# A change to a kernel

A Trainium2 kernel in Tile. Each change is traced through the code before it is run; then its result is given, and at the end why.

## The inputs

From the reference program:

~~~python
D_MODEL = 1024
BATCH = 1
SEQ = 256
DEPTH = 2
N_MIXERS = 2
N_MLA_LAYERS = (DEPTH + 1) // 2
N_SB_LAYERS = DEPTH // 2
BLOCK_Q = 128
EPS = 1e-6
MLA_HEADS = 8
MLA_Q_LORA = 384
MLA_KV_LORA = 256
MLA_NOPE = 128
MLA_ROPE = 64
MLA_V = 128
ROPE_THETA = 10000.0
POS_OFFSET_MAX = 4096
SB_HEADS = 8
SB_HEAD_DIM = D_MODEL // SB_HEADS
MEM_LEN = 256
MEM_HEADS = 4
MEM_HEAD_DIM = 128
D_FF = 4 * D_MODEL
NEG_BIG = -1e30
N_A_LAYERS = DEPTH // 2
N_B_LAYERS = DEPTH - N_A_LAYERS
ALPHA = (2.0 * DEPTH) ** 0.25
BETA = (8.0 * DEPTH) ** -0.25
LN_EPS = 1e-5
NEG_INF = -1e30
RET_HEADS = 4
RET_QK_DIM = D_MODEL // RET_HEADS
RET_V_DIM = 2 * D_MODEL // RET_HEADS
RET_CHUNK = 128
RET_IN = 2 * RET_HEADS * RET_QK_DIM + 2 * RET_HEADS * RET_V_DIM
NSA_HEADS = 16
NSA_GROUPS = 4
NSA_REP = NSA_HEADS // NSA_GROUPS
NSA_HEAD_DIM = D_MODEL // NSA_HEADS
N_BRANCH = 3
CMP_STRIDE = 16
CMP_LEN = 2 * CMP_STRIDE
CMP_HIDDEN = 256
SLC_BLOCK = 64
SLC_TOPK = 16
WINDOW = 512
Q_BLOCK = 128
def setup_inputs(seed=0):
    out = dict(first_inputs(seed))
    for name, value in second_inputs(seed + 1).items():
        if name != "x":
            out[name + "_2"] = value
    return out
def setup_inputs(seed=0):
    import zlib
    import numpy as np
    out = dict(_drawn_inputs(seed))
    spreads = {}
    factors = {'norm_mix': 3.725,
     'norm_cross': 8.0,
     'norm_mem': 7.554,
     'mla_g_q': 8.0,
     'mla_g_kv': 5.909,
     'ada_b_2': 3.32,
     'kv_ada_b_2': 29.213,
     'cmp_pe_2': 8.0,
     'cmp_b1_2': 62.566}
    for name, (base, spread) in spreads.items():
        noise = np.random.default_rng([zlib.crc32(name.encode()), seed]).standard_normal(out[name].shape)
        drawn = base * np.exp(spread * noise) if base else spread * noise
        out[name] = jnp.asarray(drawn.astype(out[name].dtype))
    for name, factor in factors.items():
        out[name] = (out[name] * factor).astype(out[name].dtype)
    return out
~~~

## The kernel

This version passes the check below. Parts that the changes do not touch are left out, as marked.

~~~python
import math
from contextlib import ExitStack
import numpy as np
import concourse.bass as bass
from concourse import mybir
F32 = mybir.dt.float32
F32R = mybir.dt.float32r
F16 = mybir.dt.float16
I32 = mybir.dt.int32
U32 = mybir.dt.uint32
AF = mybir.ActivationFunctionType
ALU = mybir.AluOpType
AX = mybir.AxisListType
PSUM = bass.MemoryType.PSUM
P = 128
S = 256
D = 1024
KT = D // P
# ... lines 19 to 21 left out
ALPHA = 4.0 ** 0.25
TWO_PI = 2.0 * math.pi
# ... lines 24 to 27 left out
PART = 64
GROUP = 4
EARLY = 32
# ... lines 31 to 34 left out
STAGES = ("mla", "cross0", "mlp0", "sb", "cross1", "mlp1", "final", "ret", "peer0", "nsa", "peer1")
def _tiles(w, cols):
    k = w.shape[0] // P
    out = []
    for c in cols:
        t = w[:, c].reshape(k, P, P)
        out.append(t)
# ... lines 42 to 64 left out
def _consts():
# ... lines 66 to 80 left out
    cols, arrs, at = {}, [], 0
    for n, a in parts.items():
        cols[n] = (at, at + a.shape[1])
        at += a.shape[1]
        arrs.append(np.asarray(a, dtype=f))
    return np.ascontiguousarray(np.concatenate(arrs, axis=1)), cols
def _ret_tables():
# ... lines 88 to 90 left out
    ang = np.arange(S, dtype=f)[:, None] * theta[None, :]
    cos = np.cos(ang.astype(np.float64)).T
    sin = np.sin(ang.astype(np.float64)).T
# ... lines 94 to 96 left out
    for h in range(RET_H):
        full = []
        for k0, q0 in ((0, 0), (P, P)):
            k = k0 + np.arange(P)
            d = q[None, q0:] - k[:, None]
            full.append(np.where(d >= 0, np.exp(np.maximum(d, 0) * lg[h]), 0.0) * dk ** -0.5)
        dec.append(np.concatenate(full, axis=1))
    return np.ascontiguousarray(np.concatenate([cos, sin] + dec, axis=1).astype(f))
VEC = {}
def _rope_cols():
# ... lines 107 to 109 left out
    ph[:64] = 0.5 * math.pi
    ph[64:96] = math.pi
    return np.stack([np.tile(inv, 4), ph, ph / TWO_PI], axis=1).astype(f)
def _vectors(a):
    parts = [
        ("norm_mix", _feat(a["norm_mix"])), ("norm_cross", _feat(a["norm_cross"])),
        ("norm_mem", _feat(a["norm_mem"])), ("norm_mlp", _feat(a["norm_mlp"])),
        ("norm_final", _feat(a["norm_final"])), ("g_q", _feat(a["mla_g_q"])),
# ... lines 118 to 123 left out
    at = 0
    for n, v in parts:
        VEC[n] = (at, at + v.shape[1])
        at += v.shape[1]
    return np.ascontiguousarray(np.concatenate([v for _, v in parts], axis=1))
def pack(a):
# ... lines 130 to 132 left out
    o["pos"] = np.ascontiguousarray(np.broadcast_to(a["positions"], (P, S)))
    o["crow"] = np.ascontiguousarray(np.broadcast_to(a["c_2"], (P, D)))
    o["vec"] = _vectors(a)
# ... lines 136 to 144 left out
    for h in range(H_MLA):
        b = h * (P + ROPE)
        r = b + P
        blocks.append(_tiles(uq, [slice(b, b + P),
                                  np.concatenate([np.arange(r, r + ROPE), np.arange(r + half, r + ROPE),
                                                  np.arange(r, r + half)])]))
        blocks.append(_tiles(ukv, [slice(h * 2 * P, h * 2 * P + P)]))
# ... lines 152 to 156 left out
    o["sb_qk"] = _pack_t(wq, [slice(s * D + h * P, s * D + (h + 1) * P) for h in range(8) for s in range(2)])
    o["sb_v"] = _pack_v(wq[:, 2 * D:])
    o["sb_o"] = _pack_t(a["sb_w_o"][0], group=GROUP)
    for i in range(2):
        o[f"xa_q{i}"] = _pack_t(a["xa_w_q"][i])
        o[f"xa_k{i}"] = _pack_t(a["xa_w_kv"][i][:, :512], group=GROUP)
# ... lines 163 to 167 left out
    o["ret_v"] = _pack_v(wr[:, 2 * D:4 * D])
    o["ret_qk"] = _pack_t(wr, [slice(s * D + h * 256 + j * P, s * D + h * 256 + (j + 1) * P)
                               for h in range(RET_H) for s in range(2) for j in range(2)])
    o["ret_g"] = _pack_t(wr[:, 4 * D:])
# ... lines 172 to 180 left out
    gate = np.concatenate([wi[:, D:], np.zeros((D, P - 48), wi.dtype)], axis=1)
# ... lines 182 to 188 left out
    for i in range(2):
# ... lines 190 to 193 left out
        o[f"peer_u{i}"] = np.ascontiguousarray(u.transpose(1, 3, 2, 0).reshape(NK, P, D))
        o[f"peer_v{i}"] = np.ascontiguousarray(a["peer_v_2"][i].reshape(NK, NK, D))
    ada = np.concatenate([a["ada_w_2"][0].T, a["ada_w_2"][1].T, a["kv_ada_w_2"].T], axis=0)
    o["ada"] = np.ascontiguousarray(ada.reshape(112, P, D))
    return o
class Stream:
    def __init__(self, k, plan):
        self.k = k
        self.grans = [g for _, gs in plan for g in gs]
        self.names = [name for name, gs in plan for _ in gs]
        self.raw = {}
# ... lines 205 to 208 left out
        self.at = 0
        self.col = 0
    def start(self):
        while self.next_dma < min(RAW_BUFS, len(self.grans)):
# ... lines 213 to 216 left out
        raw = self.k.stream.tile([P, 1024], F32, name="raw", bufs=RAW_BUFS)
        self.k.nc.sync.dma_start(raw, self.grans[g])
        self.raw[g] = raw
        self.next_dma += 1
    def _conv(self):
        g = self.next_conv
        k = self.k
        raw = self.raw.pop(g)
# ... lines 225 to 234 left out
        self.rests.append(rest)
# ... lines 236 to 239 left out
    def ahead(self):
        self.rest()
        while self.next_conv < min(self.at + AHEAD, len(self.grans)):
# ... lines 243 to 245 left out
    def block(self, name, cols):
        if self.col + cols > 1024:
            self.skip()
        if self.col == 0:
            self.conv.pop(self.at - 1, None)
            self.k.tick()
            self.ahead()
            self.k.run_posts()
# ... lines 254 to 265 left out
class TileSum:
    def __init__(self, k, ps, n, start=True):
        self.k, self.ps, self.n, self.start = k, ps, n, start
    def square(self, i, src):
        sq = self.k.act.tile([P, S], F32, name="sq", bufs=2)
        self.k.nc.scalar.activation(sq, src, AF.Square)
        self.add(i, sq)
    def add(self, i, x):
        k = self.k
        mm = k.nc.tensor.matmul
        if i == 0:
            self.acc = x
        elif i < self.n - 1:
            prev = self.acc
            if i == 1:
                self.acc = k.act.tile([P, S], F32, name="acc", bufs=2)
# ... lines 282 to 288 stand in the diff
    def __init__(self, tc, aps, ctx):
        self.tc, self.nc, self.a, self.ctx = tc, tc.nc, aps, ctx
        self.defer = []
        self.posts = []
        self.bg = []
        self.pool_share = 4
    def tick(self):
        for g in list(self.bg):
            try:
                next(g)
            except StopIteration:
                self.bg.remove(g)
    def drain_bg(self):
        while self.bg:
            self.tick()
    def logexp(self):
        self.nc.scalar.preload_act_table_set("natural_log_exp_and_others")
    def post(self, f):
        self.posts.append(f)
    def run_posts(self):
        p, self.posts = self.posts, []
        for f in p:
            f()
    def later(self, f, tiles=1):
        self.defer.append([tiles, f])
# ... lines 314 to 322 stand in the diff
            f()
    def c(self, name):
        a, b = self.ccols[name]
        return self.const[:, a:b]
    def v(self, name, i):
        a, b = VEC[name]
        assert a + i < b
        return self.vec[:, a + i:a + i + 1]
    def mm3(self, ps, wh, wl, xh, xl, start, stop):
        mm = self.nc.tensor.matmul
# ... lines 333 to 339 stand in the diff
            banks.append(t)
        mm = self.nc.tensor.matmul
        done = 0
        if self.ws.at == 0:
# ... lines 344 to 349 stand in the diff
                done += 1
                if self.ws.at == 0 and done == 2:
                    self.ws._conv()
                    self.ws.rest()
            self.run_posts()
            for n in range(GROUP):
                wh, wl = self.ws.block(name, P)
                o = banks[n // 2][:, n % 2, :]
                kw = dict(skip_group_check=True)
# ... lines 359 to 365 stand in the diff
        self.run_posts()
        for n in range(first, nt):
            ps = (psum or self.ps).tile([P, S], F32, name=tag)
            d = self.due()
            for i in range(kt):
                wh, wl = self.ws.block(name, P)
                self.mm3(ps, wh, wl, xh[:, i, :], xl[:, i, :], i == 0, i == kt - 1)
            for f in d:
                f()
            evac(n, ps)
    def lin_v(self, name, xh, xl, kt, cg, evac):
        mm = self.nc.tensor.matmul
        self.run_posts()
        for g in range(cg):
            pt = []
            for b in range(2):
                ps = self.ps.tile([P, 512], F32, name="lin")
                pt.append(ps)
            d = self.due()
            for i in range(kt):
                wh, wl = self.ws.block(name, 512)
                for b in range(2):
                    t = slice(b * P, (b + 1) * P)
                    mm(pt[b], xh[:, i, t], wh, start=i == 0, stop=False)
                    mm(pt[b], xl[:, i, t], wh, start=False, stop=False)
                    mm(pt[b], xh[:, i, t], wl, start=False, stop=i == kt - 1)
            for f in d:
                f()
            for b in range(2):
                evac(g, b, pt[b])
    def split(self, h, l, src, scale=None):
        vec = self.nc.vector
        self.run_posts()
        if scale is None:
            self.nc.scalar.activation(h, src, AF.Copy)
            self.post(lambda: vec.tensor_tensor(l, src, h.bitcast(F32), op=ALU.subtract))
        else:
            self.nc.scalar.activation(h, src, AF.Copy, scale=scale)
            self.post(lambda: vec.scalar_tensor_tensor(l, src, scale, h.bitcast(F32), op0=ALU.mult, op1=ALU.subtract))
    def rstd(self, ps, n, eps, pool, name, width=S, out=None):
        nc = self.nc
        v = pool.tile([P, width], F32, name="meanc", bufs=1)
        nc.vector.tensor_scalar(v, ps, 1.0 / n, eps, op0=ALU.mult, op1=ALU.add)
        return self.rstd_of(v, pool, name, width, out)
    def rstd_of(self, v, pool, name, width=S, out=None):
        nc = self.nc
        y = pool.tile([P, width], F32, name="modt", bufs=2)
        t = pool.tile([P, width], F32, name="modt", bufs=2)
# ... lines 414 to 420 left out
    def setup(self):
        nc, ctx, tc = self.nc, self.ctx, self.tc
        cp = ctx.enter_context(tc.tile_pool(name="const", bufs=1))
        self.cp = cp
        self.stream = ctx.enter_context(tc.tile_pool(name="stream", bufs=1))
        self.xp = ctx.enter_context(tc.tile_pool(name="xres", bufs=1))
        arr, self.ccols = _consts()
        self.const = cp.tile([P, arr.shape[1]], F32, name="consts")
        self.vec = cp.tile([P, self.a["vec"].shape[1]], F32, name="vecs")
        self.X = self.xp.tile([P, KT, S], F32, name="X")
        self.mod = cp.tile([P, 112], F32, name="mod")
        self.ident = self.c("ident")
        self.ones = cp.tile([P, P], F32, name="onesm")
        nc.vector.memset(self.ones, 1.0)
    def early_load(self, u):
        x = lambda c0, c1: self.nc.sync.dma_start(self.X[:, c0:c1, :], self.a["xT"][:, c0:c1, :])
        if u == 0:
            self.nc.sync.dma_start(self.vec, self.a["vec"])
            x(0, 2)
        elif u == 1:
# ... lines 441 to 447 stand in the diff
        nc, cp = self.nc, self.cp
        self.iota8 = cp.tile([P, P, 8], F16, name="iota8")
        nc.vector.tensor_copy(self.iota8, self.c("iota").unsqueeze(2).to_broadcast([P, P, 8]))
    def open_ps(self):
# ... lines 452 to 473 stand in the diff
        c2 = float(np.float32(round(rest * 2 ** 21) / 2 ** 21))
# ... lines 475 to 495 stand in the diff
        for j in range(112 + 2):
            if j < 112:
                t = pool.tile([P, D], F32, name="adaw", bufs=3)
                nc.sync.dma_start(t, self.a["ada"][j])
                tiles[j] = t
            if j >= 2:
                t = tiles.pop(j - 2)
                nc.vector.tensor_tensor_reduce(out=t, in0=t, in1=crow, scale=1.0, scalar=0.0,
                                               op0=ALU.mult, op1=ALU.add, accum_out=self.mod[:, j - 2:j - 1])
            yield
            if j % 4:
                yield
        a, b = VEC["ada_b"][0], VEC["kv_ada_b"][1]
        nc.vector.tensor_tensor(self.mod, self.mod, self.vec[:, a:b], op=ALU.add)
        for c0 in (8, 32, 48 + 8, 48 + 32, 96 + 8):
            nc.vector.tensor_scalar(self.mod[:, c0:c0 + 8], self.mod[:, c0:c0 + 8], 1.0, None, op0=ALU.add)
# ... lines 512 to 528 stand in the diff
        def evac(n, ps):
            x = self.X[:, n, :]
            if scale is None:
                nc.vector.tensor_tensor(x, ps, x, op=ALU.add)
            else:
                t = self.act.tile([P, S], F32, name="modt", bufs=2)
                nc.vector.tensor_tensor(t, ps, scale, op=ALU.mult)
                nc.vector.tensor_tensor(x, t, x, op=ALU.add)
            if nxt is not None:
                self.norm_tile(nxt, n, x)
# ... lines 539 to 549 stand in the diff
        nc = self.nc
        s = pool.tile([P, 384], F32, name="ss", bufs=sb)
        mx = pool.tile([P, 2], F32, name="mx", bufs=5)
        sm = pool.tile([P, 2], F32, name="sm", bufs=5)
        cm = self.c("cmask")
# ... lines 555 to 579 left out
    def out_bank(self):
        self.run_posts()
# ... lines 582 to 584 left out
        mm = self.nc.tensor.matmul
# ... lines 586 to 589 left out
    class Pipe:
        def __init__(self, steps, lag):
            self.steps, self.lag, self.q = steps, list(lag) + [0], []
        def push(self, h):
            self.q.append([h, 0, None, 0])
            self.run()
        def run(self):
# ... lines 597 to 605 left out
        def drain(self):
            while self.q:
                self.run()
        def pre(self, every, head=lambda e: e):
            def f(i):
                if i % every == 0:
                    self.run()
                while any(head(e[0]) <= i for e in self.q):
                    self.run()
            return f
        def gen(self):
            while self.q:
                self.run()
                yield
    def mla(self):
# ... lines 621 to 627 stand in the diff
            krot = mp.tile([P, S], F32, name="krot")
            kpe = mp.tile([P, S], F32, name="kpe")
# ... lines 630 to 635 stand in the diff
                    self.norm_tile(cq, n, p)
                elif n < 5:
                    self.norm_tile(ckv, n - 3, p)
                    if n == 4:
                        rr["x"] = rs()
# ... lines 641 to 647 stand in the diff
                    r2 = self.act.tile([P, S], F32, name="mean", bufs=1)
                    nc.vector.tensor_mul(r2, r, r)
                    v = mp.tile([P, 2, S], F32, name="vqk")
                    for j, (st, m) in enumerate(((cq, QL), (ckv, KVL))):
                        nc.vector.scalar_tensor_tensor(v[:, j, :], st["ps"], 1.0 / m, r2, op0=ALU.mult, op1=ALU.mult)
# ... lines 653 to 655 left out
                        rr[key] = rqk[:, j * S:(j + 1) * S]
                        nc.vector.tensor_mul(rr[key], rr[key], r)
                    nc.vector.tensor_tensor(rqcs, rr["q"], self.cs, op=ALU.mult)
                    nc.vector.tensor_tensor(kpe, kpe, self.cs, op=ALU.mult)
# ... lines 660 to 668 stand in the diff
                if g == 0 and b == 0:
                    pk = self.ps.tile([P, S], F32, name="o", bufs=1)
                    nc.tensor.matmul(pk, self.c("dup"), kpe, start=True, stop=True)
                    nc.scalar.copy(krot, pk)
# ... lines 673 to 675 left out
                nc.scalar.activation(V[:, b, g * 512:(g + 1) * 512], p, AF.Copy, scale=rkcol[:, b:b + 1])
            self.mem_k(0, lat_norms)
            self.iota_table()
            self.bg.append(self.ada_gen())
# ... lines 680 to 682 left out
            oh = mp.tile([P, KT, S], F32R, name="oh")
            ol = mp.tile([P, KT, S], F32R, name="ol")
# ... lines 685 to 694 left out
            def out(h, pT):
                c = slice(h * P, (h + 1) * P)
                o = self.pv(pT, V[:, 0, c], V[:, 1, c])
                self.split(oh[:, h, :], ol[:, h, :], o)
            pipe = self.Pipe([lambda h, _: scores(*h), lambda h, s: self.soft_norm(*s), lambda h, s: tr(h, s),
                              lambda h, t: out(h[0], t)], (1, 1, 1))
            for h in range(H_MLA):
                dst = []
                for j in range(3):
                    t = mp.tile([P, S], F32, name=f"qk{j}", bufs=2)
                    dst.append(t)
                def evac_q(n, p):
                    nc.vector.tensor_tensor(dst[n], p, (rq, rqcs)[n], op=ALU.mult)
                def evac_k(n, p):
                    nc.vector.tensor_tensor(dst[2], p, rr["k"], op=ALU.mult)
                self.lin_t("mla_heads", cq["h"], cq["l"], 3, 2, evac_q)
                self.lin_t("mla_heads", ckv["h"], ckv["l"], 2, 1, evac_k)
                self.later(lambda h=h, dst=dst: pipe.push((h, dst)), 2)
            self.flush()
            self.bg.append(pipe.gen())
            self.mem_v(0)
            pipe.drain()
            self.nxt = self.norm_begin("norm_cross", 0)
            self.resid("mla_o", oh, ol, KT, self.nxt)
    def mem_load(self):
        self.memn = self.mempool.tile([P, KT, S], F32, name="memn")
        self.nc.sync.dma_start(self.memn, self.a["memT"])
    def mem_k(self, i, hook=None):
        nc = self.nc
        mp = self.mempool
        mk = self.memkv.tile([P, 4, S], F32, name="memk", bufs=2)
        if i == 0:
            st = self.norm_begin("norm_mem", 0, pool=mp, tag="m", bank="s")
            self.mk, self.mst, self.mem_r = [mk], [st], None
        else:
            st = {"h": mp.tile([P, KT, S], F32R, name="mh", bufs=1), "l": mp.tile([P, KT, S], F32R, name="ml", bufs=1)}
            self.mk.append(mk)
            self.mst.append(st)
# ... lines 733 to 745 stand in the diff
        for n in range(4):
            nc.gpsimd.tensor_tensor(mk[:, n, :], mk[:, n, :], self.mem_r, op=ALU.mult)
    def cols(self, r, dst):
        pt = self.ps.tile([P, 512], F32, name="t", bufs=1)
        for j in range(2):
            self.nc.tensor.transpose(pt[:, j * P:(j + 1) * P], r[:, j * P:(j + 1) * P], self.ident)
        self.nc.vector.tensor_copy(dst, pt.rearrange("p (j k) -> p j k", k=P)[:, :2, 0])
# ... lines 753 to 758 left out
    def cross(self, i):
        nc, tc = self.nc, self.tc
        st = self.nxt
        rs = self.late(st, D, "rs")
        mm = nc.tensor.matmul
        scale = P ** -0.5
        with tc.tile_pool(name="cross", bufs=1, reuse_waits="tile") as mp:
            oh = mp.tile([P, 4, S], F32R, name="coh")
            ol = mp.tile([P, 4, S], F32R, name="col")
# ... lines 768 to 794 left out
            def out(h, pT):
                o = self.out_bank()
                for m in range(2):
                    mm(o, self.mv[i][:, m, h * P:(h + 1) * P], pT[:, m * S:(m + 1) * S], start=m == 0, stop=m == 1)
                self.split(oh[:, h, :], ol[:, h, :], o)
            pipe = self.Pipe([lambda h, _: scores(*h), lambda h, s: norm(*s), lambda h, s: tr(h, s),
                              lambda h, t: out(h[0], t)], (1, 1, 1))
            def evac(n, p):
                q = mp.tile([P, S], F32, name="q", bufs=2)
                nc.vector.tensor_tensor(q, p, rs(), op=ALU.mult)
                self.later(lambda: pipe.push((n, q)))
            self.lin_t(f"xa_q{i}", st["h"], st["l"], KT, 4, evac)
            self.flush()
            if i == 0:
                self.bg.append(pipe.gen())
                self.mem_k(1)
                self.mem_v(1)
                pipe.drain()
            self.nxt = self.norm_begin("norm_mlp", i * KT)
            self.resid(f"xa_o{i}", oh, ol, 4, self.nxt, pre=pipe.pre(1, lambda e: e[0]))
    def mlp(self, i):
        nc, tc = self.nc, self.tc
        st = self.nxt
        rs = self.late(st, D, "rs")
        with tc.tile_pool(name="mlp", bufs=1, reuse_waits="tile") as mp:
            yh = mp.tile([P, 32, S], F32R, name="yh")
            yl = mp.tile([P, 32, S], F32R, name="yl")
            def evac(n, p):
# ... lines 823 to 828 left out
                if n == 1:
                    rs()
            self.lin_t(f"mlp_in{i}", st["h"], st["l"], KT, 32, evac)
            r2 = mp.tile([P, S], F32, name="r2")
            nc.vector.tensor_mul(r2, rs(), rs())
# ... lines 834 to 840 stand in the diff
        st = self.nxt
        rs = self.late(st, D, "rs")
        mm = nc.tensor.matmul
        scale = P ** -0.5
        with tc.tile_pool(name="sb", bufs=1, reuse_waits="tile") as mp:
            V = mp.tile([P, 2, D], F32, name="V")
            rcol = mp.tile([P, 2], F32, name="rcol")
            box = {}
            def evac_v(g, b, p):
                if "r" not in box:
                    box["r"] = rs()
                    self.cols(box["r"], rcol)
                nc.scalar.activation(V[:, b, g * 512:(g + 1) * 512], p, AF.Copy, scale=rcol[:, b:b + 1])
            self.lin_v("sb_v", st["h"], st["l"], KT, 2, evac_v)
            oh = mp.tile([P, KT, S], F32R, name="oh")
            ol = mp.tile([P, KT, S], F32R, name="ol")
# ... lines 857 to 873 left out
            def sums(h, zs):
# ... lines 875 to 878 left out
                mm(p[:, P:256], self.ones, sp[:, 256:384], start=False, stop=True)
# ... lines 880 to 886 left out
                nc.scalar.activation(z, z, AF.Exp)
                return z
            def out(h, a):
                c = slice(h * P, (h + 1) * P)
# ... lines 891 to 897 stand in the diff
                    t = mp.tile([P, S], F32, name=f"qk{j}", bufs=2)
# ... lines 899 to 909 stand in the diff
        t = self.act.tile([P, S], F32, name="modt", bufs=2)
        (eng or self.nc.vector).tensor_scalar(t, src, self.modcol(sc, n), self.modcol(sh, n), op0=ALU.mult, op1=ALU.add)
        self.split(h, l, t)
# ... lines 913 to 925 stand in the diff
            self.nc.gpsimd.tensor_scalar(x, x, ALPHA, None, op0=ALU.mult)
    def ret(self):
        nc, tc = self.nc, self.tc
        mm = nc.tensor.matmul
        xh, xl = self.h1
        with tc.tile_pool(name="ret", bufs=1, reuse_waits="tile") as mp:
# ... lines 932 to 934 left out
            V = mp.tile([P, 2, 2048], F32, name="V")
            on = mp.tile([P, 16, S], F32, name="on")
            yh = mp.tile([P, 16, S], F32R, name="yh")
            yl = mp.tile([P, 16, S], F32R, name="yl")
            def evac_v(g, b, p):
                m = mp.tile([P, 1], F32, name="vm", bufs=4)
                v = V[:, b, g * 512:(g + 1) * 512]
# ... lines 942 to 944 left out
            self.lin_v("ret_v", xh, xl, KT, 4, evac_v)
# ... lines 946 to 955 left out
            def out(h, a):
                pss = self.ps.tile([P, S], F32, name="sum", bufs=1)
                for d in range(4):
                    c = slice(h * 512 + d * P, h * 512 + (d + 1) * P)
                    o = self.pv(a, V[:, 0, c], V[:, 1, c])
                    sq = self.act.tile([P, S], F32, name="sq", bufs=2)
                    nc.scalar.activation(sq, o, AF.Square)
                    nc.vector.tensor_copy(on[:, h * 4 + d, :], o)
                    mm(pss, self.ones, sq, start=d == 0, stop=d == 3)
                return pss
            def norm(h, pss):
                r = self.rstd(pss, RET_DV, LN_EPS, self.act, "rs")
# ... lines 968 to 970 left out
            pipe = self.Pipe([lambda h, _: scores(*h), lambda h, s: out(h[0], s), lambda h, t: norm(h[0], t)], (1, 1))
            for h in range(RET_H):
# ... lines 973 to 975 left out
                def evac(n, p):
# ... lines 977 to 979 left out
                    dst = (q, k)[n // 2]
# ... lines 981 to 983 left out
                    nc.vector.tensor_mul(dst[:, 0, :], x1, cos)
                    nc.gpsimd.tensor_mul(t1, x2, sin)
                    nc.vector.tensor_tensor(dst[:, 0, :], dst[:, 0, :], t1, op=ALU.subtract)
                    nc.vector.tensor_mul(dst[:, 1, :], x1, sin)
                    nc.gpsimd.tensor_mul(t2, x2, cos)
                    nc.vector.tensor_tensor(dst[:, 1, :], dst[:, 1, :], t2, op=ALU.add)
                self.lin_t("ret_qk", xh, xl, KT, 4, evac)
                self.later(lambda h=h, q=q, k=k: pipe.push((h, (q, k))))
            def evac_g(n, p):
# ... lines 993 to 995 left out
                self.split(yh[:, n, :], yl[:, n, :], sg)
                if pipe.q:
                    self.later(pipe.run)
            self.lin_t("ret_g", xh, xl, KT, 16, evac_g)
            self.flush()
            pipe.drain()
            self.logexp()
# ... lines 1003 to 1010 stand in the diff
            b = self.vec[:, b0 + c * KT:b0 + (c + 1) * KT]
            nc.vector.tensor_tensor(t[:, 2 * j, :], g, self.mod[:, sc:sc + KT], op=ALU.mult)
            nc.vector.tensor_tensor(t[:, 2 * j + 1, :], b, self.mod[:, sc:sc + KT], op=ALU.mult)
            nc.vector.tensor_tensor(t[:, 2 * j + 1, :], t[:, 2 * j + 1, :], self.mod[:, sh:sh + KT], op=ALU.add)
            self.lnab[sc, sh] = t[:, 2 * j, :], t[:, 2 * j + 1, :]
        ab = self.cp.tile([P, 2, 3 * KT], F32, name="lnx")
        for i, c0 in enumerate((g0, b0)):
            nc.vector.tensor_scalar(ab[:, i, :], self.vec[:, c0:c0 + 3 * KT], ALPHA, None, op0=ALU.mult)
# ... lines 1019 to 1028 left out
    def ln_stats(self):
        nc = self.nc
        self.flush()
        mean = self.act.tile([P, S], F32, name="mean", bufs=1)
        m2 = self.act.tile([P, S], F32, name="meanc", bufs=1)
        nc.vector.tensor_scalar(mean, self.ln_ps[:, 0, :], 1.0 / D, None, op0=ALU.mult)
        for n in range(KT):
            nc.gpsimd.tensor_tensor(self.X[:, n, :], self.X[:, n, :], mean, op=ALU.subtract)
        nc.vector.tensor_tensor(m2, mean, mean, op=ALU.mult)
        nc.vector.scalar_tensor_tensor(m2, self.ln_ps[:, 1, :], 1.0 / D, m2, op0=ALU.mult, op1=ALU.subtract)
        nc.vector.tensor_scalar(m2, m2, 0.0, LN_EPS, op0=ALU.max, op1=ALU.add)
        self.ln_r = self.rstd_of(m2, self.act, "rs")
    def ln_resid(self, name, yh, yl, kt, layer, which):
        ps = self.ps.tile([P, 2, S], F32, name="sum", bufs=1)
        self.ln_begin(ps)
        self.lin_t(name, yh, yl, kt, KT, lambda n, p: self.ln_in(n, p, layer, which))
        self.ln_stats()
    def ln_tile(self, n):
        x = self.X[:, n, :]
        self.nc.vector.tensor_tensor(x, x, self.ln_r, op=ALU.mult)
    def ln_map(self, n, h, l, ab):
        nc = self.nc
        a, b = (v[:, n:n + 1] for v in ab)
        x = self.X[:, n, :]
        t = self.act.tile([P, S], F32, name="modt", bufs=2)
        nc.scalar.activation(h[:, n, :], x, AF.Identity, scale=a, bias=b)
        nc.vector.tensor_scalar(t, x, a, b, op0=ALU.mult, op1=ALU.add)
        nc.vector.tensor_tensor(l[:, n, :], t, h[:, n, :].bitcast(F32), op=ALU.subtract)
# ... lines 1057 to 1060 left out
    def ln_store(self, c, store):
        nc = self.nc
        for n in range(KT):
            x = self.X[:, n, :]
            self.ln_tile(n)
# ... lines 1066 to 1071 left out
    def peer(self, layer):
        nc, tc = self.nc, self.tc
        mm = nc.tensor.matmul
        es = ExitStack()
        hh = self.act.tile([P, KT, S], F32R, name="xh", bufs=1)
        hl = self.act.tile([P, KT, S], F32R, name="xl", bufs=1)
        for n in range(KT):
            self.ln_tile(n)
            self.ln_map(n, hh, hl, self.lnab[layer * 48 + 32, layer * 48 + 24])
# ... lines 1081 to 1093 left out
        tp = tk.enter_context(tc.tile_pool(name="topk", bufs=1, reuse_waits="tile"))
        pe = tk.enter_context(tc.tile_pool(name="pe", bufs=2, space=PSUM, reuse_waits="tile"))
        keys = tp.tile([P, 16, NK], F32, name="keys")
        nc.scalar.dma_start(keys, self.a[f"peer_k{layer}"])
        sv, si = [], []
        for b in range(2):
            t = tp.tile([P, 16, TOPK], F32, name=f"sv{b}")
            sv.append(t)
            t = tp.tile([P, 16, TOPK], U32, name=f"si{b}")
            si.append(t)
        work = []
        def top16(vals, idx, src):
            nc.vector.max(vals[:, 0:8], src)
            nc.vector.max_index(idx[:, 0:8], vals[:, 0:8], src)
            nc.vector.match_replace(src, vals[:, 0:8], src, -3e38)
            nc.vector.max(vals[:, 8:16], src)
            nc.vector.max_index(idx[:, 8:16], vals[:, 8:16], src)
        spt = {}
        def evac_q(n, p):
            q = tp.tile([P, S], F32, name="q", bufs=2)
            nc.scalar.copy(q, p)
            def score():
# ... lines 1116 to 1122 left out
                if n % 4 == 3:
                    for b in range(2):
                        s = tp.tile([P, 4, NK], F32, name=f"sc{b}", bufs=3)
                        nc.scalar.copy(s.rearrange("p a b -> p (a b)"), spt[b])
                        for j in range(4):
                            work.append(lambda b=b, j=j, s=s: top16(sv[b][:, n - 3 + j, :], si[b][:, n - 3 + j, :],
                                                                    s[:, j, :]))
            self.later(score)
        def tile2(shape, dt, name):
            r = []
            for b in range(2):
                t = tp.tile(shape, dt, name=f"{name}{b}", bufs=1)
                r.append(t)
            return r
        def route():
            done = 0
            while done < 32:
# ... lines 1140 to 1143 left out
                yield
# ... lines 1145 to 1153 left out
            yield
            yield
            for b in range(2):
                for h in range(8):
                    top16(cv[b][:, h, :], ci[b][:, h, :], comb[b][:, h, :, :].rearrange("p a b -> p (a b)"))
                    yield
            ix = []
            for j in range(2):
                ix.append(tile2([P, P], F32, f"ix{j}"))
            ai = tp.tile([P, 8, TOPK], U32, name="ai", bufs=1)
            af = tp.tile([P, 8, TOPK], F32, name="af", bufs=1)
            ohf = [comb[b].rearrange("p h k a -> p (h k) a") for b in range(2)]
            for j in range(2):
                for b in range(2):
# ... lines 1168 to 1177 left out
                    yield
                yield
                for b in range(2):
                    nc.vector.tensor_reduce(ix[j][b], ohf[b], axis=AX.X, op=ALU.add)
                    yield
# ... lines 1183 to 1186 left out
            yield
            for b in range(2):
                nc.scalar.activation(w[b], w[b], AF.Exp)
            yield
# ... lines 1191 to 1194 left out
            yield
            yield
            pt = []
            for b in range(2):
                t = pw.tile([P, 512], F32, name="w")
                pt.append(t)
                for i, src in enumerate((ix[0][b], ix[1][b], w[b].rearrange("p h k -> p (h k)"))):
                    nc.tensor.transpose(t[:, i * P:(i + 1) * P], src, self.ident)
            yield
            for b in range(2):
# ... lines 1205 to 1208 left out
                ws = tp.tile([P, P], F32, name="wscaled", bufs=1)
# ... lines 1210 to 1212 left out
            yield
        self.bg.append(route())
        share, self.pool_share = self.pool_share, 2
        self.lin_head(f"peer_q{layer}", hh, hl, KT, evac_q, pw, "w")
        self.lin_t(f"peer_q{layer}", hh, hl, KT, 16, evac_q, psum=pu, tag="u", first=GROUP)
        self.flush()
        def u_chunks(c0, c1, dst, per=None):
            for c in range(c0, c1, 2):
# ... lines 1221 to 1228 left out
                nc.scalar.activation(dst[:, c - c0:c - c0 + 2, :].rearrange("p a b -> p (a b)"), p, AF.Gelu_apprx_tanh)
        def w_gen(part, segs, ab):
# ... lines 1231 to 1244 left out
            def product(i):
                A, B = live.pop(i)
# ... lines 1247 to 1251 left out
            def scale(i):
                pc = live.pop(i).rearrange("p t c -> p c t")
# ... lines 1254 to 1256 left out
            for i in range(n + 2):
# ... lines 1258 to 1263 left out
                yield
        u_chunks(0, PART, G0)
        assert not self.bg
        tk.close()
        ab = es.enter_context(tc.tile_pool(name="ab", bufs=1, reuse_waits="tile"))
# ... lines 1269 to 1271 left out
        for j in range(4):
            t = pv.tile([P, 2, S], F32, name=f"vo{j}")
            vo.append(t)
        def v_chunks(G, n, first, last):
            sp = {}
            def prep(c):
                if c < n:
                    gh = ab.tile([P, 2, S], F32R, name="gh", bufs=2)
                    gl = ab.tile([P, 2, S], F32R, name="gl", bufs=2)
                    self.split(gh, gl, G[:, c:c + 2, :])
                    sp[c] = gh, gl
            prep(0)
            for c in range(0, n, 2):
                gh, gl = sp.pop(c)
                for j in range(2):
                    wh, wl = self.ws.block(f"peer_v{layer}", D)
                    if j == 0:
                        prep(c + 2)
                    for d in range(KT):
# ... lines 1291 to 1294 left out
                        mm(o, wh[:, ds], gh[:, j, :], start=fst and d % 2 == 0, stop=False, skip_group_check=True)
                        mm(o, wh[:, ds], gl[:, j, :], start=False, stop=False, skip_group_check=True)
                        mm(o, wl[:, ds], gh[:, j, :], start=False, stop=lst, skip_group_check=True)
        LATE = PART - EARLY
        self.pool_share = 1
        self.bg.append(w_gen(0, [(G0, PART, 0)], ab))
# ... lines 1301 to 1306 left out
        self.bg.append(w_gen(1, [(G1, EARLY, 0), (G0, LATE, EARLY)], ab))
# ... lines 1308 to 1310 left out
        self.logexp()
        v_chunks(G1, EARLY, False, False)
        v_chunks(G0, LATE, False, True)
        ps = pw.tile([P, 2, S], F32, name="w")
# ... lines 1315 to 1319 left out
    def nsa(self):
        nc, tc = self.nc, self.tc
        mm = nc.tensor.matmul
        with ExitStack() as es:
# ... lines 1324 to 1326 left out
            h1 = self.act.tile([P, KT, S], F32R, name="xh", bufs=1), self.act.tile([P, KT, S], F32R, name="xl", bufs=1)
# ... lines 1328 to 1332 left out
            for n in range(KT):
                self.ln_tile(n)
                self.ln_map(n, kh, kl, self.lnab[104, 96])
            for n in range(KT):
                self.ln_map(n, *h1, self.lnab[56, 48])
# ... lines 1338 to 1341 left out
            for c in range(2):
                z = mp.tile([P, NSA_G, CMP_N, 16], F32, name=f"Z{c}")
                Z.append(z)
# ... lines 1345 to 1354 left out
            pe0 = VEC["cmp_pe"][0]
            def windows(src, lo, par):
                base = src[lo:lo + 64, par:par + 1]
                return bass.AP(tensor=base.tensor, offset=base.offset, ap=[list(base.ap[0]), [16, CMP_N], [2, 16]])
            def zbuild(c, p, swapped):
                for e in range(2):
                    for par in range(2):
                        src = nat[:, c * 2 + p, :] if e == par else swapped
                        lo = par * 64
                        pe = self.vec[lo:lo + 64, pe0 + c * 16:pe0 + c * 16 + 16]
                        nc.vector.tensor_tensor(Z[c][lo:lo + 64, 2 * p + e], windows(src, lo, par),
                                                pe.unsqueeze(1).to_broadcast([64, CMP_N, 16]), op=ALU.add)
            def evac_k(n, p):
                if n < 4:
# ... lines 1369 to 1373 left out
                    self.later(sw)
# ... lines 1375 to 1378 left out
            self.lin_head("nsa_k", kh, kl, KT, evac_k, self.ps, "lin")
            self.lin_t("nsa_k", kh, kl, KT, 8, evac_k, first=GROUP)
# ... lines 1381 to 1385 left out
            pg = self.ps.tile([P, 2, 256], F32, name="lin")
            for i in range(KT):
                wh, wl = self.ws.block("nsa_gate", P)
                for b in range(2):
                    t = slice(b * P, (b + 1) * P)
                    kw = dict(skip_group_check=True)
                    mm(pg[:, b, :48], h1[0][:, i, t], wh[:, :48], start=i == 0 and b == 0, stop=False, **kw)
                    mm(pg[:, b, :48], h1[1][:, i, t], wh[:, :48], start=False, stop=False, **kw)
# ... lines 1394 to 1413 left out
            oh = mp.tile([P, KT, S], F32R, name="kh")
            ol = mp.tile([P, KT, S], F32R, name="kl")
# ... lines 1416 to 1450 left out
            acc = {}
# ... lines 1452 to 1489 left out
            pipe = self.Pipe([s0, sn, s1, s2], (2, 1, 2))
# ... lines 1491 to 1501 left out
            pipe.drain()
            self.ln_resid("nsa_o", oh, ol, KT, 1, 0)
def plan_of(stages, a):
# ... lines 1505 to 1510 left out
    def peer(i):
        u, v = f"peer_u{i}", f"peer_v{i}"
        late = PART - EARLY
# ... lines 1514 to 1529 left out
def body(tc, aps, out, stages=STAGES):
    nc = tc.nc
    with ExitStack() as ctx:
# ... lines 1533 to 1542 left out
        if "mla" in stages:
            k.mempool = mem.enter_context(tc.tile_pool(name="mem", bufs=1))
# ... lines 1545 to 1549 left out
        for s in stages:
# ... lines 1551 to 1569 left out
            elif s == "ret":
                if s == stages[0]:
# ... lines 1572 to 1574 left out
                    k.h1 = (k.act.tile([P, KT, S], F32R, name="xh", bufs=1),
                            k.act.tile([P, KT, S], F32R, name="xl", bufs=1))
# ... lines 1577 to 1613 left out
~~~

## The check

Each version is built for the chip and then run in the instruction-level simulator with its race detector on. The run must end, and the outputs must be finite and agree with the reference within bounds. A version can fail by a data race, a semaphore race, a deadlock, NaN or inf, wrong values, a read of memory that it has not written, or a refusal by the build. The simulator fills memory that was never written with NaN and refuses most reads of bytes that still belong to an earlier tile. Tile gives a tile its slot at its first write; tiles of one tag take their slots in the order in which the code first writes them, while other ready work may be reordered; a deadlock over slots is found when the kernel is built.

## Change 1, to the kernel above

~~~diff
--- before.py
+++ after.py
@@ -282,7 +282,7 @@
             k.nc.gpsimd.tensor_tensor(self.acc, prev, x, op=ALU.add)
         if i == self.n - 2:
             acc = self.acc
-            k.later(lambda: mm(self.ps, k.ones, acc, start=self.start, stop=False, skip_group_check=True))
+            k.later(lambda: mm(self.ps, k.ones, acc, start=self.start, stop=False, skip_group_check=True), 2)
         if i == self.n - 1:
             k.later(lambda: mm(self.ps, k.ones, x, start=False, stop=True, skip_group_check=True))
 class Kern:
@@ -314,9 +314,10 @@
     def due(self, cap=3):
         for d in self.defer:
             d[0] -= 1
-        run = [d for d in self.defer if d[0] <= 0][:cap]
-        self.defer = [d for d in self.defer if d not in run]
-        return [f for _, f in run]
+        run = []
+        while self.defer and self.defer[0][0] <= 0 and len(run) < cap:
+            run.append(self.defer.pop(0)[1])
+        return run
     def flush(self):
         d, self.defer = self.defer, []
         for _, f in d:
@@ -333,7 +334,7 @@
         mm(ps, wh, xh, start=start, stop=False)
         mm(ps, wh, xl, start=False, stop=False)
         mm(ps, wl, xh, start=False, stop=stop)
-    def lin_head(self, name, xh, xl, kt, evac, psum, tag, pre=None, look=5):
+    def lin_head(self, name, xh, xl, kt, evac, psum, tag, pre=None, look=5, hook=None):
         banks = []
         for j in range(GROUP // 2):
             t = psum.tile([P, 2, S], F32, name=tag)
@@ -344,6 +345,7 @@
             self.ws._conv()
             self.ws.rest()
         for i in range(kt):
+            d = self.due(2)
             self.run_posts()
             while pre and done < min(i + look, kt):
                 pre(done)
@@ -359,7 +361,10 @@
                 mm(o, wh, xh[:, i, :], start=i == 0 and n % 2 == 0, stop=False, **kw)
                 mm(o, wh, xl[:, i, :], start=False, stop=False, **kw)
                 mm(o, wl, xh[:, i, :], start=False, stop=i == kt - 1, **kw)
-        self.flush()
+            for f in d:
+                f()
+            if hook:
+                hook(i)
         for n in range(GROUP):
             evac(n, banks[n // 2][:, n % 2, :])
     def lin_t(self, name, xh, xl, kt, nt, evac, psum=None, tag="lin", first=0):
@@ -441,7 +446,6 @@
             x(2, 4)
             x(4, 6)
             x(6, 8)
-            self.rope_load()
         elif u == 3:
             self.nc.sync.dma_start(self.const, self.a["consts"])
     def iota_table(self):
@@ -452,22 +456,20 @@
         es = ExitStack()
         self.ps = es.enter_context(self.tc.tile_pool(name="ps", bufs=3, space=PSUM, reuse_waits="tile"))
         return es
-    def rope_load(self):
-        if not hasattr(self, "mempool"):
-            return
+    def rope_table(self, room):
+        nc = self.nc
         self.cs = self.mempool.tile([P, S], F32, name="cs")
-        self.pos = self.act.tile([P, S], I32, name="modt", bufs=2)
-        self.nc.sync.dma_start(self.pos, self.a["pos"])
-    def rope_table(self):
-        nc, tp = self.nc, self.act
-        pi = self.pos
-        ang = tp.tile([P, S], F32, name="mean", bufs=1)
-        t = tp.tile([P, S], F32, name="meanc", bufs=1)
         inv, ph, pht = (self.v("rope", i) for i in range(3))
-        nc.vector.tensor_copy(ang, pi)
+        ang, t = room[:, 0:S], room[:, S:2 * S]
+        pos = room[:, 2 * S:3 * S].bitcast(I32)
+        nc.sync.dma_start(pos, self.a["pos"])
+        yield
+        nc.vector.tensor_copy(ang, pos)
         nc.vector.tensor_scalar(ang, ang, inv, None, op0=ALU.mult)
+        yield
         nc.vector.tensor_scalar(t, ang, 1.0 / TWO_PI, pht, op0=ALU.mult, op1=ALU.add)
         nc.vector.tensor_scalar(t, t, 12582912.0, None, op0=ALU.add)
+        yield
         nc.vector.tensor_scalar(t, t, -12582912.0, None, op0=ALU.add)
         c1 = 6.28125
         rest = TWO_PI - c1
@@ -475,21 +477,28 @@
         c3 = rest - c2
         for cst in (c1, c2, c3):
             nc.vector.scalar_tensor_tensor(ang, t, -cst, ang, op0=ALU.mult, op1=ALU.add)
+            yield
         nc.vector.tensor_scalar(ang, ang, ph, None, op0=ALU.add)
         nc.vector.tensor_scalar(ang, ang, 3.1415925, -3.1415925, op0=ALU.min, op1=ALU.max)
+        yield
         nc.scalar.activation(self.cs, ang, AF.Sin)
+        self.logexp()
     def silu_c(self):
         nc = self.nc
         self.crow = self.adap.tile([P, D], F32, name="crow", bufs=1)
         e = self.adap.tile([P, D], F32, name="adaw", bufs=3)
         nc.sync.dma_start(self.crow, self.a["crow"])
+        yield
+        yield
         nc.scalar.activation(e, self.crow, AF.Exp, scale=-1.0)
+        yield
         nc.scalar.activation(e, e, AF.Ln, bias=1.0)
+        yield
         nc.scalar.activation(e, e, AF.Exp, scale=-1.0)
         nc.vector.tensor_tensor(self.crow, self.crow, e, op=ALU.mult)
     def ada_gen(self):
         nc, pool = self.nc, self.adap
-        self.silu_c()
+        yield from self.silu_c()
         yield
         crow = self.crow
         tiles = {}
@@ -512,17 +521,20 @@
     def norm_begin(self, gname, gi, kts=KT, tag="x", pool=None, bank="sum"):
         st = {}
         pool = pool or self.act
-        st["h"] = pool.tile([P, kts, S], F32R, name=tag + "h", bufs=1)
-        st["l"] = pool.tile([P, kts, S], F32R, name=tag + "l", bufs=1)
+        if gname:
+            st["h"] = pool.tile([P, kts, S], F32R, name=tag + "h", bufs=1)
+            st["l"] = pool.tile([P, kts, S], F32R, name=tag + "l", bufs=1)
         st["ps"] = self.ps.tile([P, S], F32, name=bank, bufs={"sum": 1, "o": 1, "s": 2}[bank])
         st["g"], st["gi"], st["kts"] = gname, gi, kts
         st["sum"] = TileSum(self, st["ps"], kts)
         return st
     def norm_tile(self, st, n, src):
         st["sum"].square(n, src)
-        self.split(st["h"][:, n, :], st["l"][:, n, :], src, self.v(st["g"], st["gi"] + n))
-    def norm_finish(self, st, n, name, out=None):
-        self.flush()
+        if st["g"]:
+            self.split(st["h"][:, n, :], st["l"][:, n, :], src, self.v(st["g"], st["gi"] + n))
+    def norm_finish(self, st, n, name, out=None, flush=True):
+        if flush:
+            self.flush()
         return self.rstd(st["ps"], n, EPS, self.act, name, out=out)
     def resid(self, name, oh, ol, kt, nxt, scale=None, pre=None):
         nc = self.nc
@@ -539,11 +551,11 @@
         if pre:
             self.lin_head(name, oh, ol, kt, evac, self.ps, "lin", pre=pre, look=1)
         self.lin_t(name, oh, ol, kt, KT, evac, first=GROUP if pre else 0)
-    def late(self, st, n, name):
+    def late(self, st, n, name, flush=True):
         box = {}
         def get():
             if "r" not in box:
-                box["r"] = self.norm_finish(st, n, name)
+                box["r"] = self.norm_finish(st, n, name, flush=flush)
             return box["r"]
         return get
     def soft_causal(self, ps, scale, pool, sb=3):
@@ -621,7 +633,7 @@
         nc, tc, ps = self.nc, self.tc, self.ps
         self.mem_load()
         st = self.norm_begin("norm_mix", 0, bank="s")
-        rs = self.late(st, D, "rs")
+        rs = self.late(st, D, "rs", flush=False)
         with tc.tile_pool(name="mla", bufs=1, reuse_waits="tile") as mp:
             cq = self.norm_begin("g_q", 0, 3, "cq", mp)
             ckv = self.norm_begin("g_kv", 0, 2, "ckv", mp, bank="o")
@@ -630,6 +642,7 @@
             rqcs = mp.tile([P, S], F32, name="rqcs")
             rkcol = mp.tile([P, 2], F32, name="rkcol")
             V = mp.tile([P, 2, D], F32, name="V")
+            self.bg.append(self.rope_table(V[:, 0, :]))
             rr = {}
             def evac(n, p):
                 if n < 3:
@@ -641,7 +654,7 @@
                 else:
                     nc.scalar.copy(kpe, p)
             def lat_norms(n):
-                if n == KT - 1:
+                if n == 4:
                     self.run_posts()
                     self.flush()
                     r = rr["x"]
@@ -660,9 +673,6 @@
                     nc.vector.tensor_tensor(kpe, kpe, r, op=ALU.mult)
             def pre(i):
                 self.norm_tile(st, i, self.X[:, i, :])
-                if i == KT - 1:
-                    self.rope_table()
-                    self.logexp()
             self.lin_head("mla_dkv", st["h"], st["l"], KT, evac, self.ps, "lin", pre=pre)
             self.lin_t("mla_dkv", st["h"], st["l"], KT, 6, evac, first=GROUP)
             def evac_v(g, b, p):
@@ -733,13 +743,11 @@
         def pre(n):
             if i == 0:
                 self.norm_tile(st, n, self.memn[:, n, :])
-                if hook:
-                    hook(n)
             else:
                 self.split(st["h"][:, n, :], st["l"][:, n, :], self.memn[:, n, :], self.v("norm_mem", i * KT + n))
         def evac_k(n, p):
             nc.scalar.copy(mk[:, n, :], p)
-        self.lin_head(f"xa_k{i}", st["h"], st["l"], KT, evac_k, self.ps, "lin", pre=pre)
+        self.lin_head(f"xa_k{i}", st["h"], st["l"], KT, evac_k, self.ps, "lin", pre=pre, hook=hook)
         if self.mem_r is None:
             self.mem_r = self.norm_finish(st, D, "memr", self.mempool)
             self.mem_col = self.mempool.tile([P, 2], F32, name="memcol")
@@ -834,7 +842,7 @@
             if i == 0:
                 self.nxt = self.norm_begin("norm_mix", KT)
             else:
-                self.nxt = self.norm_begin("norm_final", 0)
+                self.nxt = self.norm_begin(None, 0)
             self.resid(f"mlp_out{i}", yh, yl, 32, self.nxt, scale=r2)
     def sb(self):
         nc, tc = self.nc, self.tc
@@ -891,7 +899,7 @@
                 o = self.pv(a, V[:, 0, c], V[:, 1, c])
                 self.split(oh[:, h, :], ol[:, h, :], o)
             pipe = self.Pipe([lambda h, _: scores(*h), lambda h, s: sums(h, s), lambda h, t: weights(*t),
-                              lambda h, t: out(h[0], t)], (1, 1, 1))
+                              lambda h, t: out(h[0], t)], (2, 1, 1))
             for h in range(8):
                 dst = []
                 for j in range(2):
@@ -899,11 +907,11 @@
                     dst.append(t)
                 def evac(n, p):
                     nc.vector.tensor_tensor(dst[n], p, box["r"], op=ALU.mult)
+                    self.later(pipe.run if n == 0 else lambda h=h, dst=dst: pipe.push((h, dst)))
                 self.lin_t("sb_qk", st["h"], st["l"], KT, 2, evac)
-                self.later(lambda h=h, dst=dst: pipe.push((h, dst)))
             self.flush()
             self.nxt = self.norm_begin("norm_cross", KT)
-            self.resid("sb_o", oh, ol, KT, self.nxt, pre=pipe.pre(2, lambda e: e[0]))
+            self.resid("sb_o", oh, ol, KT, self.nxt, pre=pipe.pre(1, lambda e: e[0]))
     def modcol(self, base, n):
         return self.mod[:, base + n:base + n + 1]
     def modulate(self, h, l, src, sc, sh, n, eng=None):
@@ -913,13 +921,16 @@
     def final(self):
         nc = self.nc
         st = self.nxt
+        self.run_posts()
         r = self.norm_finish(st, D, "rs")
         self.h1 = self.act.tile([P, KT, S], F32R, name="xh", bufs=1), self.act.tile([P, KT, S], F32R, name="xl", bufs=1)
+        self.ln_r = r
+        for n in range(KT):
+            self.ln_tile(n)
+            self.ln_map(n, *self.h1, self.lnab["final"])
         for n in range(KT):
             x = self.X[:, n, :]
-            nc.vector.scalar_tensor_tensor(x, x, self.v("norm_final", n), r, op0=ALU.mult, op1=ALU.mult)
-            self.modulate(self.h1[0][:, n, :], self.h1[1][:, n, :], x, 8, 0, n)
-        self.scale_x()
+            nc.gpsimd.tensor_scalar(x, x, self.v("norm_final", n), ALPHA, op0=ALU.mult, op1=ALU.mult)
     def scale_x(self):
         for n in range(KT):
             x = self.X[:, n, :]
@@ -1003,8 +1014,10 @@
             self.ln_resid("ret_o", yh, yl, 16, 0, 0)
     def ln_cols(self):
         nc = self.nc
-        t = self.cp.tile([P, 8, KT], F32, name="lnab")
-        self.lnab = {}
+        t = self.cp.tile([P, 9, KT], F32, name="lnab")
+        self.lnab = {"final": (t[:, 8, :], self.mod[:, 0:KT])}
+        f0 = VEC["norm_final"][0]
+        nc.vector.tensor_tensor(t[:, 8, :], self.vec[:, f0:f0 + KT], self.mod[:, KT:2 * KT], op=ALU.mult)
         g0, b0 = VEC["ln_g"][0], VEC["ln_b"][0]
         for j, (c, sc, sh) in enumerate(((0, 32, 24), (1, 104, 96), (1, 56, 48), (2, 80, 72))):
             g = self.vec[:, g0 + c * KT:g0 + (c + 1) * KT]
~~~

### Trace

1. The hunks in order.
 - TileSum: the `acc` matmul is deferred by 2 instead of 1.
 - `due`: a FIFO whose head blocks the rest.
 - `lin_head`: `due(2)` at the top of each i, `d` and `hook` run after the matmuls, the closing `flush` is gone.
 - `rope_load` is gone. `rope_table` becomes a generator over `V[:, 0, :]`, and `silu_c` becomes a generator.
 - `norm_begin(None)` allocates no h/l. `late` gains `flush=False`, used in `mla`.
 - `lat_norms` fires at n == 4, as a hook after the matmuls.
 - `sb`: pipe lags (2,1,1), a `pipe.run` on n == 0, `pre(1)`.
 - `final` uses `ln_tile`/`ln_map` with `lnab["final"]`, and `lnab` has 9 columns of KT.

2. Does `rs()` with `flush=False` read bank "s" before its sum is complete? In `lin_head("mla_dkv")` look is 5. i=0 runs pre 0..4, i=1 runs pre 5, i=2 runs pre 6 and queues acc(2). At i=3 `due` makes acc 1, then pre 7 queues x(1). At i=4 both reach 0, both are popped under cap 2, and both are issued after the matmuls of i=4, acc (start) first. `rs()` is called in `evac(4)`, after all eight i. The sum is complete.

3. The cq and ckv sums. Evacs 0..3 queue cqA(2), cqX(1), ckvA(2). At n=4 they become 1, 0, 1 and the head blocks. `evac(4)` queues ckvX(1). At n=5 the first three are issued. ckvX is popped at i=0 of `xa_k0`. `lat_norms` runs as the hook after i=4, flushes, and then reads `cq["ps"]` and `ckv["ps"]`. All four matmuls precede it in program order.

4. Slots of `sq` (bufs=2). At `evac(4)` sq2 is held for cqX and sq3 for ckvA, and neither matmul has been emitted. The new Square needs the slot of sq2. Is that a cycle? cqX needs sq2 and, through its bank, cqA. cqA needs its own gpsimd add of sq0 and sq1. None of them needs the new square, so ready PE work can go ahead of the blocked ACT write. In `xa_k0`, i=0, the second memory square likewise waits for ckvX, which needs its sq and ckvA. The dependency graph has no cycle. The same form occurs in peer: `evac_q` writes four `q` tiles with bufs=2 in `lin_head`'s closing loop, while each `score` is deferred to the following `lin_t`. No cycle over slots is found.

5. Slots of `acc` (bufs=2). The X sum's acc is freed at i=4, cq uses one, and memory uses the other. ln sums keep their queue order under the FIFO, so a `start=True` queued first is still issued first in a shared bank. That matters because the Trainium skill's PSUM page states that a first_mm clears the bits of the whole bank in the written quadrants.

6. Rope generator. Tick 1 issues the DMA of pos into `V[:, 0, 512:768]`. Tick 2 does the copy and inv. Tick 3 does t. Ticks 4, 5, 6 do c1, c2, c3. Tick 7 does the phase and clamp. Tick 8 does Sin. `mla_dkv` has 8*4+2*8 = 48 blocks of 128 columns, that is 6 granules and 6 ticks. `xa_k0` takes 4 blocks per i, so it ticks at i=0 (7), i=2 (8) and i=4 (9). The hook at i=4 reads `self.cs` after tick 8. `self.cs` is written in time, with one tick to spare.

7. Who else touches V? `evac_v` fills it through `lin_v`, whose `evac_v` reads `rkcol` and works on `krot` from the kpe that `lat_norms` scales. The printed `mem_k(0, lat_norms)` call comes before the omitted lines 680 to 682, where that call must stand. So V is written after Sin has read `room[:, 0:S]`, and Tile orders the write after the read. All of V is rewritten (b 0..1, g 0..1). The bitcast keeps 4-byte elements, and 3*256 columns fit in 1024.

8. Could the pos DMA on sync deadlock with the raw loads? It is issued at tick 1, behind raw loads whose slots earlier conversions free. None of those conversions reads pos, so there is no cycle.

9. `silu_c` holds one `adaw` tile across yields. The other `adaw` tiles come only after `yield from`, and Exp, Ln, Exp stay in order in the one generator. Four more ticks lengthen `ada_gen`. The drain before `mod` is used lies in omitted lines.

10. `lin_head` without the last flush. `mem_k(0)` flushes in `norm_finish`. `resid` sums are issued by `due` in the next stage's first group, so before its `rs()`, for example in `evac(0)` of cross or n == 1 in mlp, and in `final` by the flush in `norm_finish`. Posted `l` halves are run by the `run_posts` after `pre` and before the block loop, so `oh`/`ol` are complete for index i.

11. `sb`: evac 0 queues `pipe.run` and evac 1 queues the push with h and dst bound. The first run meets an empty queue, and `pre` in cross(0) already calls `run` after `drain`. Two runs per head with four lag steps keep fewer heads in flight than one run with three. `flush` precedes `resid`, and `pre` forces head i out.

12. `final`: the old value was x·r·g·mod[8+n] + mod[n]. The new one has a = g·mod[8:16] and b = mod[0:8] on X·r, which is equal. X then becomes X·r·g·ALPHA, as before with `scale_x`. The gpsimd instruction has an SBUF operand, a [P,1] fp32 scalar and an immediate, and touches no PSUM. Tile orders it after the `ln_map` reads. The 1.0 is already in mod[8:16] once `ada_gen` has ended.

13. Is `lnab["final"]` set before `final`? The call of `ln_cols` is in omitted lines of `body`, and no printed line contradicts the order. `st["h"]` is not read for the None norm: `norm_tile` guards it and `final` reads only the sum.

14. Weighing. The riskiest new access is the `self.cs` read in `lat_norms`, closed by the tick count of 8 against the hook after tick 9. Next is the `sq` slot pressure, closed by the acyclic dependency of cqX. The placement of `ln_cols` remains unseen. The forecast is a pass.

Verdict before the run: it passes the check (chance of passing: 81 in 100).

### Result

The version passed the check.

## Why change 1 passed

A near version deadlocked:

~~~text
DeadlockException: Deadlock detected!
Tile raw_8824 (needed by I-8825, InstDMACopy from kernel.py::218) is waiting for a slot of tag 'raw' (without tag= or offset=, a tile's tag is its name) of pool 'stream' (bufs=4); all of that tag's slots are held by raw_8597, raw_8628, raw_8664, raw_8694.
Tile xh_8761 (needed by I-8765, InstActivation from kernel.py::1064) is waiting for a slot of tag 'xh' (without tag= or offset=, a tile's tag is its name) of pool 'act' (bufs=1); all of that tag's slots are held by xh_7643.
If the tiles on a line above must be live at the same time, raise bufs= for their tag or give some of them another tag.
  line 1619, in kernel: with tile.TileContext(nc) as tc:
~~~

From that version to this one:

~~~diff
--- before.py
+++ after.py
@@ -522,6 +522,7 @@
         st = {}
         pool = pool or self.act
-        st["h"] = pool.tile([P, kts, S], F32R, name=tag + "h", bufs=1)
-        st["l"] = pool.tile([P, kts, S], F32R, name=tag + "l", bufs=1)
+        if gname:
+            st["h"] = pool.tile([P, kts, S], F32R, name=tag + "h", bufs=1)
+            st["l"] = pool.tile([P, kts, S], F32R, name=tag + "l", bufs=1)
         st["ps"] = self.ps.tile([P, S], F32, name=bank, bufs={"sum": 1, "o": 1, "s": 2}[bank])
         st["g"], st["gi"], st["kts"] = gname, gi, kts
@@ -530,5 +531,6 @@
     def norm_tile(self, st, n, src):
         st["sum"].square(n, src)
-        self.split(st["h"][:, n, :], st["l"][:, n, :], src, self.v(st["g"], st["gi"] + n))
+        if st["g"]:
+            self.split(st["h"][:, n, :], st["l"][:, n, :], src, self.v(st["g"], st["gi"] + n))
     def norm_finish(self, st, n, name, out=None, flush=True):
         if flush:
@@ -841,5 +843,5 @@
                 self.nxt = self.norm_begin("norm_mix", KT)
             else:
-                self.nxt = self.norm_begin("norm_final", 0)
+                self.nxt = self.norm_begin(None, 0)
             self.resid(f"mlp_out{i}", yh, yl, 32, self.nxt, scale=r2)
     def sb(self):
@@ -920,4 +922,5 @@
         nc = self.nc
         st = self.nxt
+        self.run_posts()
         r = self.norm_finish(st, D, "rs")
         self.h1 = self.act.tile([P, KT, S], F32R, name="xh", bufs=1), self.act.tile([P, KT, S], F32R, name="xl", bufs=1)
~~~

The weakest place is the hand-over of `xh` in `final`. `split` writes `h` at once but only posts the subtract that reads `h` and writes `l`. Each `split` starts with `run_posts()`, so after the last tile of `mlp_out1` one post is left. `flush` inside `norm_finish` runs `defer`, not `posts`.

In the near version `norm_begin("norm_final", 0)` gave `xh` its tile (likely xh_7643). `final` then went straight to `ln_map`, whose `nc.scalar.activation(h[:, n, :], ...)` needs the single slot. The pending subtract would be traced only at a later `run_posts()`, after that write. It also reads `X[:, 7, :]`, which by then the gpsimd `tensor_scalar` in `final` rewrites after `ln_map` has read it. So the old `xh` waits for the subtract, and the subtract waits for `ln_map`, which waits for the slot of the old `xh`. The message names I-8765, an InstActivation, waiting for `xh`, held by xh_7643. The waiting `raw` tile is likely a consequence.

The rule comes from the message and the code: with bufs=1 an access of the old tile that waits for work behind the new tile's first write must be traced before that write.

Here `norm_begin(None, 0)` allocates no h/l, `if st["g"]:` makes no split, and `self.run_posts()` in `final` empties the list. Which of these alone suffices was not run. In the passing kernel before the change, `modulate` went through `split`, whose leading `run_posts()` issued the pending subtract first.

On a chip. No chip run of this version is shown, and a pass in the simulator leaves that open.

The trace in hindsight. The pass was forecast, but on the `self.cs` timing and the `sq` slots. Nothing tested whether a posted subtract outlives its tile: step 1 leaves `self.run_posts()` in `final` off its list, step 12 checks the arithmetic, the operands and the order after the `ln_map` reads, and step 13 the place of `ln_cols` and that `st["h"]` is not read.

Recounted: 48 blocks of 128 columns give 6 ticks, `xa_k0` ticks at i=0, 2 and 4, Sin is at tick 8; `silu_c` has 4 yields.

Steps 7, 8, 9 and 13 rest on left-out lines (the V call, `_conv`, the drain, `ln_cols`); step 4's freedom of order is partly a guess. The pass settles the slot doubts of steps 4 and 8 and the `ln_cols` order.

To carry over. When a change replaces a call that drained a list of postponed instructions, such as `split` by `ln_map`, check that every postponed access to a single-slot tile is issued before the next tile of that tag is first written.
